# A change to a kernel

A Trainium2 kernel in Tile. Each change is traced through the code before it is run; then its result is given, and at the end why.

## The inputs

From the reference program:

~~~python
D_MODEL = 1024
BATCH = 1
SEQ = 1024
DEPTH = 1
N_MIXERS = 3
CONF_CONV_WIDTH = 31
POOL_WINDOWS = (2, 4, 8, 16)
POOL_GROUPS = len(POOL_WINDOWS)
POOL_GROUP_DIM = D_MODEL // POOL_GROUPS
SHORT_CONV_WIDTH = 3
FFN_CONV_WIDTH = 3
D_FF = 2816
RMS_EPS = 1e-6
LN_EPS = 1e-5
N_A = (DEPTH + N_MIXERS - 1) // N_MIXERS
N_B = (DEPTH + N_MIXERS - 2) // N_MIXERS
N_C = (DEPTH + N_MIXERS - 3) // N_MIXERS
kernel_name = "hybrid_interleaved_conv_pool_shortconv_trunk"
_drawn_inputs = setup_inputs
def setup_inputs(seed: int = 0) -> dict:
    key = jax.random.key(seed)
    ks = iter(jax.random.split(key, 40))
    d, f = D_MODEL, D_FF
    def nrm(shape, scale):
        return scale * jax.random.normal(next(ks), shape, jnp.float32)
    def gain(shape):
        return 1.0 + nrm(shape, 0.05)
    return {
        "x": nrm((BATCH, SEQ, d), 1.0),
        "c": nrm((BATCH, d), 1.0),
        "mod_w": nrm((DEPTH, d, 6 * d), 0.5 * d ** -0.5),
        "mod_b": nrm((DEPTH, 6 * d), 0.02),
        "norm_pre_mix": gain((DEPTH, d)),
        "norm_post_mix": gain((DEPTH, d)),
        "norm_pre_ffn": gain((DEPTH, d)),
        "norm_post_ffn": gain((DEPTH, d)),
        "a_pw1_w": nrm((N_A, d, 2 * d), d ** -0.5),
        "a_pw1_b": nrm((N_A, 2 * d), 0.02),
        "a_dw_w": nrm((N_A, CONF_CONV_WIDTH, d), CONF_CONV_WIDTH ** -0.5),
        "a_dw_b": nrm((N_A, d), 0.02),
        "a_ln_g": gain((N_A, d)),
        "a_ln_b": nrm((N_A, d), 0.02),
        "a_pw2_w": nrm((N_A, d, d), d ** -0.5),
        "a_pw2_b": nrm((N_A, d), 0.02),
        "b_group_w": nrm((N_B, POOL_GROUPS, POOL_GROUP_DIM, POOL_GROUP_DIM), POOL_GROUP_DIM ** -0.5),
        "b_group_b": nrm((N_B, d), 0.02),
        "b_scale": gain((N_B, d)),
        "c_in_w": nrm((N_C, d, 3 * d), d ** -0.5),
        "c_conv_w": nrm((N_C, SHORT_CONV_WIDTH, d), SHORT_CONV_WIDTH ** -0.5),
        "c_out_w": nrm((N_C, d, d), d ** -0.5),
        "f_up_w": nrm((DEPTH, d, 2 * f), d ** -0.5),
        "f_dw_w": nrm((DEPTH, FFN_CONV_WIDTH, 2 * f), FFN_CONV_WIDTH ** -0.5),
        "f_dw_b": nrm((DEPTH, 2 * f), 0.02),
        "f_down_w": nrm((DEPTH, f, d), f ** -0.5),
    }
def setup_inputs(seed=0):
    import zlib
    import numpy as np
    out = dict(_drawn_inputs(seed))
    spreads = {}
    factors = {'norm_pre_mix': 3.542,
     'norm_post_mix': 3.367,
     'norm_pre_ffn': 2.823,
     'norm_post_ffn': 4.145,
     'a_pw1_b': 8.0,
     'a_dw_b': 5.197,
     'a_ln_g': 3.225,
     'a_ln_b': 8.0,
     'a_pw2_b': 5.717,
     'f_dw_b': 7.528}
    for name, (base, spread) in spreads.items():
        noise = np.random.default_rng([zlib.crc32(name.encode()), seed]).standard_normal(out[name].shape)
        drawn = base * np.exp(spread * noise) if base else spread * noise
        out[name] = __import__('jax').numpy.asarray(drawn.astype(out[name].dtype))
    for name, factor in factors.items():
        out[name] = (out[name] * factor).astype(out[name].dtype)
    return out
~~~

## The kernel

This version passes the check below. Parts that the changes do not touch are left out, as marked.

~~~python
from contextlib import ExitStack
import concourse.bass as bass
import concourse.tile as tile
from concourse import mybir
from concourse.masks import make_identity
from concourse._compat import with_exitstack
F32 = mybir.dt.float32
F32R = mybir.dt.float32r
AF = mybir.ActivationFunctionType
ALU = mybir.AluOpType
PSUM = bass.MemoryType.PSUM
DRAM = bass.MemoryType.DRAM
P = 128
T = 1024
D = 1024
F = 2816
KD = D // P
NB = 2
TB = T // NB
NT = TB // P
NPAIR = F // P
CHUNKS = ((0, 12), (12, 22))
CHUNKS1 = ((0, 8), (8, 16), (16, 22))
CW = 31
POOL_TAPS = 7
SHARED = 4
PAD = CW - 1
RMS_EPS = 1e-6
LN_EPS = 1e-5
_OFF = {}
_n = 0
for _name, _w in (
    ("c", KD), ("mb_shm", KD), ("mb_scm", KD), ("mb_shf", KD), ("mb_scf", KD), ("pre_mix", KD), ("pre_ffn", KD), ("b1", 2 * KD), ("dww", KD * CW), ("dwb", KD),
    ("lng", KD), ("lnb", KD), ("fw", 2 * NPAIR * 3), ("fb", 2 * NPAIR),
):
    _OFF[_name] = _n
    _n += _w
NV = _n
@with_exitstack
def trunk_kernel(ctx, tc, x, vec, rows, mod_ch, mod_hp, w1, w2, wup, wdn, out):
    nc = tc.nc
    cst = ctx.enter_context(tc.tile_pool(name="cst", bufs=1))
    pa = ctx.enter_context(tc.tile_pool(name="pa", bufs=20))
    pu = ctx.enter_context(tc.tile_pool(name="pu", bufs=11))
    early = ctx.enter_context(ExitStack())
    pu1 = early.enter_context(tc.tile_pool(name="pu1", bufs=8, side="right"))
    pq = early.enter_context(tc.tile_pool(name="pq", bufs=3, side="right"))
    py = early.enter_context(tc.tile_pool(name="py", bufs=8, side="right"))
    pg = early.enter_context(tc.tile_pool(name="pg", bufs=1, side="right"))
    pr = ctx.enter_context(tc.tile_pool(name="pr", bufs=3))
    pw = ctx.enter_context(tc.tile_pool(name="pw", bufs=4))
    sm = ctx.enter_context(tc.tile_pool(name="sm", bufs=4))
    ps = ctx.enter_context(tc.tile_pool(name="ps", bufs=6, space=PSUM))
    pc = ctx.enter_context(tc.tile_pool(name="pc", bufs=2, space=PSUM))
    dr = ctx.enter_context(tc.tile_pool(name="dr", bufs=1, space=DRAM))
    uid = [0]
    def nm(s):
        uid[0] += 1
        return f"{s}_{uid[0]}"
    def bank():
        return ps.tile([P, 512], F32, tag="bank", name=nm("bank"))
    def cbank():
        return pc.tile([P, 512], F32, tag="cbank", name=nm("cbank"))
    def tA():
        return pa.tile([P, 2, 512], F32R, tag="A", name=nm("A"))
    def tAf():
        return pa.tile([P, 2, 512], F32, tag="A", name=nm("Af"))
    def tU():
        return pu.tile([P, PAD + 512], F32, tag="U", name=nm("U"))
    def tU1():
        return pu1.tile([P, PAD + 512], F32, tag="U1", name=nm("U1"))
    def tY():
        return py.tile([P, 1024], F32, tag="Y", name=nm("Y"))
    def small(n, tag):
        return sm.tile([P, n], F32, tag=tag, name=nm(tag))
    v = cst.tile([P, NV], F32, name="vecs")
    nc.sync.dma_start(v, vec)
    def V(name, i, n=1):
        o = _OFF[name] + i
        return v[:, o:o + n]
    ident = cst.tile([P, P], F32, name="ident")
    make_identity(nc, ident)
    ones = cst.tile([P, P], F32, name="ones")
    nc.gpsimd.memset(ones, 1.0)
    over_d = cst.tile([P, P], F32, name="over_d")
    nc.gpsimd.memset(over_d, 1.0 / D)
    first = cst.tile([P, 32], F32, name="first")
    nc.gpsimd.memset(first, 0.0)
    nc.gpsimd.memset(first[:, 0:1], 1.0)
    mhalf = cst.tile([P, 1], F32, name="mhalf")
    nc.gpsimd.memset(mhalf, -0.5)
    def rsqrt(dst, t, src, scale, eps):
        nc.gpsimd.tensor_scalar(t, src, scale, eps, op0=ALU.mult, op1=ALU.add)
        nc.gpsimd.tensor_tensor(dst, t, mhalf, op=ALU.pow)
    cz = cst.tile([P, KD, 32], F32, name="cz")
    nc.gpsimd.memset(cz, 0.0)
    nc.scalar.activation(cz[:, :, 0], V("c", 0, KD), AF.Silu)
    sh_m = cst.tile([P, KD], F32, name="sh_m")
    s_m = cst.tile([P, KD], F32, name="s_m")
    sh_f = cst.tile([P, KD], F32, name="sh_f")
    s_f = cst.tile([P, KD], F32, name="s_f")
    scb = cst.tile([P, 2, KD], F32, name="scb")
    nc.vector.tensor_scalar(scb[:, 0], V("mb_scm", 0, KD), 1.0, None, op0=ALU.add)
    nc.vector.tensor_scalar(scb[:, 1], V("mb_scf", 0, KD), 1.0, None, op0=ALU.add)
    dma = [None]
    def channel_vectors(k):
        ws = []
        for g in range(2):
            w = tAf().rearrange("p a b -> p (a b)") if k > 1 else tY()
            dma[0] = nc.sync.dma_start(w, mod_ch[k, g])
            ws.append(w)
        return ws
    def channel_partials(ws):
        bk = cbank()
        for g in range(2):
            for q in range(4):
                nc.tensor.matmul(
                    bk[32 * q:32 * q + 32, 0:256], cz[:, 4 * g + q], ws[g][:, 256 * q:256 * (q + 1)],
                    start=g == 0, stop=g == 1)
        part = tU()
        nc.scalar.copy(part[:, 0:256], bk[:, 0:256])
        return bk, part
    def channel_sums(k, bk, part):
        for g in range(2):
            nc.tensor.matmul(bk[:, 256 + g:257 + g], part[:, g * P:(g + 1) * P], ones[:, 0:1], start=True, stop=True)
        nc.vector.tensor_tensor(sh_m[:, k:k + 1], bk[:, 256:257], V("mb_shm", k), op=ALU.add)
        nc.vector.scalar_tensor_tensor(
            s_m[:, k:k + 1], bk[:, 257:258], scb[:, 0, k:k + 1], V("pre_mix", k), op0=ALU.add, op1=ALU.mult)
    def piece_loads(p, h):
        ws = []
        for q in range(4):
            w = tY()
            nc.sync.dma_start(w, mod_hp[p, h, q])
            ws.append(w)
        return ws
# ... lines 136 to 147 left out
    def into_channels(fin):
        def use(part, h):
            b = bank()
            for q in range(4):
                nc.tensor.matmul(b[:, q:q + 1], part[:, q * P:(q + 1) * P], ones[:, 0:1], start=True, stop=True)
            fin(b[:, 0:4], slice(4 * h, 4 * h + 4))
        return use
    def fin_sh(b, ks):
        nc.vector.tensor_tensor(sh_f[:, ks], b, V("mb_shf", 0, KD)[:, ks], op=ALU.add)
    def fin_s(b, ks):
        nc.vector.tensor_tensor(s_f[:, ks], b, scb[:, 1, ks], op=ALU.add)
        nc.vector.tensor_tensor(s_f[:, ks], s_f[:, ks], V("pre_ffn", 0, KD)[:, ks], op=ALU.mult)
    def row_sums(p, row, h, ws, g):
        hs = slice(h * 512, (h + 1) * 512)
        acc = tU()
        nc.gpsimd.memset(acc[:, :512], 0.0)
        nc.sync.dma_start(acc[0:1, :512], rows[row:row + 1, hs])
        for kt in range(KD):
            e = kt % 2
            nc.vector.scalar_tensor_tensor(
                acc[:, :512], ws[kt // 2][:, e * 512:(e + 1) * 512], cz[:, kt, 0:1], acc[:, :512], op0=ALU.mult, op1=ALU.add)
        def use():
            b = bank()
            nc.tensor.matmul(b, ones, acc[:, :512], start=True, stop=True)
            nc.vector.tensor_tensor(g[:, hs], b, g[:, hs], op=ALU.mult)
        return use
    def spread(row, name):
        g = (cst if name == "g_f" else pg).tile([P, D], F32, name=name)
        nc.sync.dma_start(g, rows[row:row + 1, :].to_broadcast([P, D]))
        return g
    def into_rows(row, norm_row, name):
        g = spread(norm_row, name)
        def early(part, h):
            nc.sync.dma_start(part[1:2, :512], rows[row:row + 1, h * 512:(h + 1) * 512])
        def use(part, h):
            hs = slice(h * 512, (h + 1) * 512)
            b = bank()
            nc.tensor.matmul(b, ones, part[:, :512], start=True, stop=True)
            nc.vector.tensor_tensor(g[:, hs], b, g[:, hs], op=ALU.mult)
        return g, early, use
    split_lo = [None]
    def split(dst, src, hi=nc.scalar, lo=nc.vector):
        if hi is nc.scalar:
            nc.scalar.activation(dst[:, 0], src, AF.Copy)
        else:
            hi.tensor_copy(dst[:, 0], src)
        split_lo[0] = lo.tensor_tensor(dst[:, 1], src, dst[:, 0].bitcast(F32), op=ALU.subtract)
    def weights(src, lo=nc.gpsimd):
        raw = pr.tile([P, 1024], F32, tag="raw", name=nm("raw"))
        dma[0] = nc.sync.dma_start(raw, src)
        w = pw.tile([P, 2, 1024], F32R, tag="W", name=nm("W"))
        split(w, raw, lo=lo)
        return w
    def mm3(o, l, r, start, stop):
        nc.tensor.matmul(o, l[0], r[0], start=start, stop=False)
        nc.tensor.matmul(o, l[0], r[1], start=False, stop=False)
        nc.tensor.matmul(o, l[1], r[0], start=False, stop=stop)
    def modulate_T(xs, s, sh, k, hi=nc.vector, lo=nc.vector):
        b = bank()
        for t in range(NT):
            nc.tensor.transpose(b[:, t * P:(t + 1) * P], xs[t][:, k * P:(k + 1) * P], ident)
        hf = tU()
        nc.scalar.activation(hf[:, :512], b, AF.Identity, bias=sh[:, k:k + 1], scale=s[:, k:k + 1])
        a = tA()
        split(a, hf[:, :512], hi=hi, lo=lo)
        return a
    def load_norm(b):
        xs = []
        for t in range(NT):
            xt = tY()
            nc.sync.dma_start(xt, x[b * TB + t * P:b * TB + (t + 1) * P, :])
            xs.append(xt)
        for xt in xs:
            n = small(4, "n1")
            ss, r = n[:, 0:1], n[:, 2:3]
            junk = tAf()
            nc.scalar.activation(junk.rearrange("p a b -> p (a b)"), xt, AF.Square, accum_out=ss)
            rsqrt(r, n[:, 1:2], ss, 1.0 / D, RMS_EPS)
            nc.vector.tensor_scalar(xt, xt, r, None, op0=ALU.mult)
        return xs
    u = [[None] * KD for _ in range(NB)]
    tail = cst.tile([P, KD, PAD], F32, name="tail")
    def pw1_weights(j, lo=nc.gpsimd):
        return weights(w1[j], lo), weights(w1[KD + j], lo)
    def pw1_step(bks, ws, h, k):
        sl = slice(k * P, (k + 1) * P)
        for o, w in zip(bks, ws):
            mm3(o, (w[:, 0, sl], w[:, 1, sl]), (h[:, 0], h[:, 1]), k == 0, k == KD - 1)
    def glu(b, j, bks):
        ba, bg = bks
        sg = tU()
        nc.scalar.activation(sg[:, :512], bg, AF.Sigmoid, bias=V("b1", KD + j))
        ut = tU() if b == 0 else tU1()
        u[b][j] = ut
        if b == 0:
            nc.gpsimd.memset(ut[:, :PAD], 0.0)
        else:
            nc.scalar.copy(ut[:, :PAD], tail[:, j])
        if b == 0:
            nc.vector.scalar_tensor_tensor(
                ut[:, PAD:PAD + 512], ba, V("b1", j), sg[:, :512], op0=ALU.add, op1=ALU.mult)
        else:
            nc.scalar.activation(ut[:, PAD:PAD + 512], ba, AF.Identity, bias=V("b1", j))
            nc.gpsimd.tensor_tensor(ut[:, PAD:PAD + 512], ut[:, PAD:PAD + 512], sg[:, :512], op=ALU.mult)
        if b == 0:
            nc.scalar.copy(tail[:, j], ut[:, 512:512 + PAD])
    def pw1_half(b, ws, bks, g):
        for k in range(KD):
            pw1_step(bks[g:g + 1], ws[g:g + 1], hT[b][k], k)
    def pw1(b, j, ws=None):
        if ws is None:
            ws = pw1_weights(j)
        bks = [bank(), bank()]
        for g in range(2):
            pw1_half(b, ws, bks, g)
        glu(b, j, bks)
    late = []
    def conv(b, j, on_pool=0):
        ut, acc = u[b][j], cbank()
        k0 = on_pool
        def tap(k):
            return V("dww", j * CW + k)
        nc.scalar.activation(acc, ut[:, k0:k0 + 512], AF.Identity, bias=V("dwb", j), scale=tap(k0))
        def rest():
            acp = None
            for k in range(on_pool):
                q = pq.tile([P, 512], F32, tag="Q", name=nm("Q"))
                nc.scalar.activation(q, ut[:, k:k + 512], AF.Copy, scale=tap(k))
                if acp is None:
                    acp = q
                else:
                    nc.gpsimd.tensor_tensor(acp, acp, q, op=ALU.add)
            for k in range(k0 + 1, CW):
                nc.vector.scalar_tensor_tensor(acc, ut[:, k:k + 512], tap(k), acc, op0=ALU.mult, op1=ALU.add)
            if on_pool:
                nc.vector.tensor_tensor(ut[:, :512], acc, acp, op=ALU.add)
            else:
                nc.scalar.copy(ut[:, :512], acc)
        if b == 0:
            late.append(rest)
        else:
            rest()
        return ut
# ... lines 291 to 320 left out
    def over_channels(tiles):
        bk = cbank()
        for q in range(KD):
            g = q % 4
            nc.tensor.matmul(bk[32 * g:32 * g + 32, :], first, tiles[q], start=q < 4, stop=q >= 4)
        part = tU()
        nc.vector.tensor_copy(part[:, :512], bk)
        return part
    def ln_center(cs):
        cs = [c[:, :512] for c in cs]
        mu = cbank()
        nc.tensor.matmul(mu, over_d, over_channels(cs)[:, :512], start=True, stop=True)
        sq = []
        for c in cs:
            nc.vector.tensor_tensor(c, c, mu, op=ALU.subtract)
            q = tU()
            if len(sq) % 2 == 0:
                nc.scalar.activation(q[:, :512], c, AF.Square)
            else:
                nc.vector.tensor_tensor(q[:, :512], c, c, op=ALU.mult)
            sq.append(q[:, :512])
        return cs, sq
    def ln_rstd(sq):
        part = over_channels(sq)
        bk = cbank()
        for t in range(NT):
            nc.tensor.matmul(bk[:, t:t + 1], part[:, t * P:(t + 1) * P], over_d[:, 0:1], start=True, stop=True)
        n = small(8, "ln")
        nc.vector.tensor_scalar(n[:, 0:4], bk[:, 0:4], LN_EPS, None, op0=ALU.add)
        nc.gpsimd.tensor_tensor(n[:, 4:8], n[:, 0:4], mhalf.to_broadcast([P, 4]), op=ALU.pow)
        dg = tU()[:, :512].rearrange("p (a b) -> p a b", b=P)
        nc.vector.tensor_tensor(
            dg, ident.unsqueeze(1).to_broadcast([P, NT, P]), n[:, 4:8].unsqueeze(2).to_broadcast([P, NT, P]), op=ALU.mult)
        r = cbank()
        nc.tensor.matmul(r, ones, dg.rearrange("p a b -> p (a b)"), start=True, stop=True)
        return r
    def ln_swish(cs, r):
        vs = []
        for k in range(KD):
            vf = tU()
            nc.vector.tensor_tensor(vf[:, :512], cs[k], r, op=ALU.mult)
            nc.scalar.activation(vf[:, :512], vf[:, :512], AF.Silu, bias=V("lnb", k), scale=V("lng", k))
            a = tA()
            split(a, vf[:, :512], hi=nc.vector)
            vs.append(a)
        return vs
    def pointwise2(b, vs, b2, g_m, x2d):
        xs = [tY() for _ in range(NT)]
        ns = [small(12, "n2") for _ in range(NT)]
        def evacuate(t, h, y):
            hs = slice(h * 512, (h + 1) * 512)
            nc.vector.tensor_tensor(xs[t][:, hs], y, b2[:, hs], op=ALU.add)
            nc.scalar.activation(y, xs[t][:, hs], AF.Square, accum_out=ns[t][:, h:h + 1])
            nc.vector.tensor_tensor(xs[t][:, hs], xs[t][:, hs], g_m[:, hs], op=ALU.mult)
            if h == 0:
                return
            tok = b * TB + t * P
            n = ns[t]
            r, r2 = n[:, 4:5], n[:, 9:10]
            nc.gpsimd.tensor_tensor(n[:, 2:3], n[:, 0:1], n[:, 1:2], op=ALU.add)
            rsqrt(r, n[:, 3:4], n[:, 2:3], 1.0 / D, RMS_EPS)
            x2 = xs[t]
            for i in range(2):
                hs = slice(i * 512, (i + 1) * 512)
                xt = tU()
                nc.sync.dma_start(xt[:, :512], x[tok:tok + P, hs])
                nc.vector.scalar_tensor_tensor(x2[:, hs], x2[:, hs], r, xt[:, :512], op0=ALU.mult, op1=ALU.add)
                nc.scalar.activation(xt[:, :512], x2[:, hs], AF.Square, accum_out=n[:, 5 + i:6 + i])
            nc.sync.dma_start(x2d[tok:tok + P, :], x2)
            nc.gpsimd.tensor_tensor(n[:, 7:8], n[:, 5:6], n[:, 6:7], op=ALU.add)
            rsqrt(r2, n[:, 8:9], n[:, 7:8], 1.0 / D, RMS_EPS)
            nc.vector.tensor_scalar(x2, x2, r2, None, op0=ALU.mult)
        for h in range(2):
            ys = []
            for t in range(NT):
                ys.append(bank())
            ws = []
            for q in range(4):
                ws.append(weights(w2[h, :, 1024 * q:1024 * (q + 1)]))
            def step(t, k, last):
                w = ws[k // 2]
                sl = slice((k % 2) * 512, (k % 2 + 1) * 512)
                a = vs[k]
                ts = slice(t * P, (t + 1) * P)
                mm3(ys[t], (a[:, 0, ts], a[:, 1, ts]), (w[:, 0, sl], w[:, 1, sl]), k == 0, last)
            kk = KD if h == 0 else KD // 2
            for k in range(kk):
                for t in range(NT):
                    step(t, k, k == KD - 1)
            for t in range(NT):
                for k in range(kk, KD):
                    step(t, k, k == KD - 1)
                evacuate(t, h, ys[t])
        return xs
    def modulate_block(xs, s, sh, hi=nc.vector, lo=nc.vector):
        return [modulate_T(xs, s, sh, k, hi, lo) for k in range(KD)]
    halo = cst.tile([P, 2, NPAIR, 2], F32, name="halo")
    hv = cst.tile([P, 2, NPAIR, 2], F32, name="hv")
    def up_pair(b, jj, h2, lo_eng=nc.gpsimd, whole=True):
        cv = []
        ws = [weights(wup[g * NPAIR + jj], lo_eng) for g in range(2)]
        bks = [bank(), bank()]
        for g in range(2):
            for k in range(KD):
                sl = slice(k * P, (k + 1) * P)
                mm3(bks[g], (ws[g][:, 0, sl], ws[g][:, 1, sl]), (h2[k][:, 0], h2[k][:, 1]), k == 0, k == KD - 1)
        for g in range(2):
            i = g * NPAIR + jj
            bk = bks[g]
            o = _OFF["fw"] + i
            wk = [v[:, o + q * 2 * NPAIR:o + q * 2 * NPAIR + 1] for q in range(3)]
            t = tU()
            nc.scalar.activation(t[:, :512], bk, AF.Identity, bias=V("fb", i), scale=wk[2])
            nc.vector.scalar_tensor_tensor(t[:, 1:512], bk[:, 0:511], wk[1], t[:, 1:512], op0=ALU.mult, op1=ALU.add)
            nc.vector.scalar_tensor_tensor(t[:, 2:512], bk[:, 0:510], wk[0], t[:, 2:512], op0=ALU.mult, op1=ALU.add)
            if b + 1 < NB:
                nc.scalar.copy(halo[:, g, jj, :], bk[:, 510:512])
            if b > 0:
                nc.gpsimd.tensor_tensor(t[:, 0:2], t[:, 0:2], hv[:, g, jj, :], op=ALU.add)
            cv.append(t)
        s = tU()
        nc.scalar.activation(s[:, :512], cv[0][:, :512], AF.Silu)
        nc.vector.tensor_tensor(s[:, :512], s[:, :512], cv[1][:, :512], op=ALU.mult)
        if not whole:
            return s[:, :512]
        a = tA()
        split(a, s[:, :512])
        return a
    def halo_terms(lo, hi):
        n = hi - lo
        for g in range(2):
            o = _OFF["fw"] + g * NPAIR + lo
            w0 = v[:, o:o + n]
            w1_ = v[:, o + 2 * NPAIR:o + 2 * NPAIR + n]
            h0, h1 = halo[:, g, lo:hi, 0], halo[:, g, lo:hi, 1]
            d0, d1 = hv[:, g, lo:hi, 0], hv[:, g, lo:hi, 1]
            t = sm.tile([P, NPAIR], F32, tag="ht", name=nm("ht"), bufs=2)
            nc.gpsimd.tensor_tensor(t[:, :n], w0, h0, op=ALU.mult)
            nc.gpsimd.tensor_tensor(d0, w1_, h1, op=ALU.mult)
            nc.gpsimd.tensor_tensor(d0, d0, t[:, :n], op=ALU.add)
            nc.gpsimd.tensor_tensor(d1, w0, h1, op=ALU.mult)
    def down_half(b, ci, h, hid, yacc, lo_eng, ns=None, done=None, before_last=None):
        lo, hi = CHUNKS[ci]
        n = hi - lo
        last = done is not None
        ys = [bank() for _ in range(NT)]
        np_ = n // 2
        def evacuate(t):
            hs = slice(h * 512, (h + 1) * 512)
            if ci == 0:
                nc.scalar.copy(yacc[t][:, hs], ys[t])
            else:
                nc.vector.tensor_tensor(yacc[t][:, hs], ys[t], yacc[t][:, hs], op=ALU.add)
                nc.scalar.activation(ys[t], yacc[t][:, hs], AF.Square, accum_out=ns[t][:, h:h + 1])
                nc.vector.tensor_tensor(yacc[t][:, hs], yacc[t][:, hs], g_f[:, hs], op=ALU.mult)
        group = []
        for q in range(np_):
            group.append((q, weights(wdn[h, :, (lo // 2 + q) * 1024:(lo // 2 + q + 1) * 1024], lo_eng)))
            if last and q == np_ - 2:
                continue
            if before_last and q == np_ - 1:
                before_last()
            for t in range(NT):
                ts = slice(t * P, (t + 1) * P)
                for qq, ww in group:
                    for e in range(2):
                        kk = 2 * qq + e
                        a = hid[kk]
                        sl = slice(e * 512, (e + 1) * 512)
                        mm3(ys[t], (a[:, 0, ts], a[:, 1, ts]), (ww[:, 0, sl], ww[:, 1, sl]), kk == 0, kk == n - 1)
                if q == np_ - 1:
                    evacuate(t)
                    if last:
                        done(t)
            group = []
    def hid_pair(sa, sb, a11, odd):
        T1, T2 = slice(0, 256), slice(256, 512)
        c = slice(256, 512) if odd else T1
        nc.scalar.activation(a11[:, 0, c], sa[:, T1], AF.Copy)
        nc.vector.tensor_tensor(a11[:, 1, c], sa[:, T1], a11[:, 0, c].bitcast(F32), op=ALU.subtract)
        a2 = tA()
        split(a2, sb)
        f = [tU()[:, :512] for _ in range(2)]
        G = nc.gpsimd
        G.tensor_tensor(f[0][:, T1], sa[:, T2], sb[:, T2], op=ALU.add)
        G.tensor_tensor(f[1][:, T1], sa[:, T1], sa[:, T2], op=ALU.subtract)
        G.tensor_tensor(f[0][:, T2], f[0][:, T1], sa[:, T1], op=ALU.subtract)
        G.tensor_tensor(f[1][:, T2], sb[:, T1], f[0][:, T2], op=ALU.subtract)
        ss = [tA(), tA()]
        for a, x in zip(ss, f):
            split(a, x, lo=G)
        def at(a, o):
            return lambda t: (a[:, 0, o + t * P:o + (t + 1) * P], a[:, 1, o + t * P:o + (t + 1) * P])
        return {
            "A11": at(a11, 256 if odd else 0), "A12": at(a2, 0), "A22": at(a2, 256),
            "S1": at(ss[0], 0), "S2": at(ss[0], 256), "S3": at(ss[1], 0), "S4": at(ss[1], 256)}
    def mm3g(o, l, r, start, stop, group):
        nc.tensor.matmul(o, l[0], r[0], start=start, stop=False, skip_group_check=group)
        nc.tensor.matmul(o, l[0], r[1], start=False, stop=False, skip_group_check=group)
        nc.tensor.matmul(o, l[1], r[0], start=False, stop=stop, skip_group_check=group)
    def down_raw(lo, n):
        raws = []
        for p in range(0, n // 2, 2):
            w = min(2, n // 2 - p)
            r = {}
            for f in range(2):
                for h in range(2):
                    k = lo + f * (n // 2) + p
                    t = pn.tile([P, 1024], F32, tag="R", name=nm("R"))
                    nc.sync.dma_start(t[:, :w * 512], wdn[h, :, k * 512:(k + w) * 512])
                    r[f, h] = t[:, :w * 512]
            raws.append((p, w, r))
        return raws
    def down_strassen(ci, lo, n, ops, raws, yacc, ns=None, done=None):
        last = done is not None
        D1, D2 = slice(0, 512), slice(512, 1024)
        X, Z, Q = [[bank() for _ in range(2)] for _ in range(3)]
        def accumulate(o, t, ds, first):
            y = yacc[t][:, ds]
            if first and ci == 0:
                nc.scalar.copy(y, o)
            else:
                nc.vector.tensor_tensor(y, o, y, op=ALU.add)
        def final(t, h, junk):
            if last:
                hs = slice(h * 512, (h + 1) * 512)
                nc.scalar.activation(junk, yacc[t][:, hs], AF.Square, accum_out=ns[t][:, h:h + 1])
                nc.vector.tensor_tensor(yacc[t][:, hs], yacc[t][:, hs], g_f[:, hs], op=ALU.mult)
        def operand(src, w, lo_eng):
            W = pw.tile([P, 2, 1024], F32R, tag="W", name=nm("W"))
            split(W[:, :, :w * 512], src, lo=lo_eng)
            return W
        V, G = nc.vector, nc.gpsimd
        def sweep(name, src, banks, start, group, lo_eng, by_token=False):
            ws = []
            for i, (p, w, r) in enumerate(raws):
                W = operand(src(i), w, lo_eng)
                ws.append((p, w, W))
                if by_token:
                    continue
                for e in range(w):
                    for t in range(2):
                        mm3g(banks[t], ops[p + e][name](t), (W[:, 0, e * 512:(e + 1) * 512], W[:, 1, e * 512:(e + 1) * 512]),
                             start and p + e == 0, p + e == n // 2 - 1, group)
            if by_token:
                for t in range(2):
                    for p, w, W in ws:
                        for e in range(w):
                            mm3g(banks[t], ops[p + e][name](t), (W[:, 0, e * 512:(e + 1) * 512], W[:, 1, e * 512:(e + 1) * 512]),
                                 start and p + e == 0, p + e == n // 2 - 1, group)
                    by_token(t)
        def combine(out, a, b):
            V.tensor_tensor(out, a, b, op=ALU.subtract)
        sweep("A11", lambda i: raws[i][2][0, 0], X, True, True, V)
        for t in range(2):
            accumulate(X[t], t, D1, True)
        sweep("A12", lambda i: raws[i][2][1, 0], Z, True, False, G)
        for p, w, r in raws:
            combine(r[0, 0], r[0, 1], r[0, 0])
            t = pn.tile([P, 1024], F32, tag="R", name=nm("R"))[:, :w * 512]
            combine(t, r[1, 1], r[0, 0])
            r["B2"] = t
        for t in range(2):
            accumulate(Z[t], t, D1, False)
            final(t, 0, Z[t])
        sweep("S2", lambda i: raws[i][2]["B2"], X, False, True, V)
        for t in range(2):
            accumulate(X[t], t + 2, D1, True)
        for p, w, r in raws:
            combine(r[0, 1], r[1, 1], r[0, 1])
        sweep("S3", lambda i: raws[i][2][0, 1], Q, True, True, V)
        for t in range(2):
            accumulate(Q[t], t + 2, D2, True)
        for p, w, r in raws:
            combine(r[1, 0], r[1, 0], r["B2"])
        sweep("S1", lambda i: raws[i][2][0, 0], X, False, True, G)
        for t in range(2):
            accumulate(X[t], t + 2, D2, False)
            final(t + 2, 1, tU()[:, :512])
        def end(banks, dt, ds, h):
            def f(t):
                accumulate(banks[t], t + dt, ds, dt == 0)
                final(t + dt, h, banks[t])
                if last:
                    done(t + dt)
            return f
        sweep("A22", lambda i: raws[i][2][1, 0], Q, False, True, V, end(Q, 2, D1, 0))
        sweep("S4", lambda i: raws[i][2][1, 1], X, False, True, V if last else G, end(X, 0, D2, 1))
    def finish(b, yacc, ns, x2d):
        def done(t):
            tok = b * TB + t * P
            x2 = [tU()[:, :512] for h in range(2)]
            n = ns[t]
            r = n[:, 4:5]
            for h in range(2):
                nc.sync.dma_start(x2[h], x2d[tok:tok + P, h * 512:(h + 1) * 512])
            nc.gpsimd.tensor_scalar(n[:, 2:3], n[:, 0:1], 1.0 / D, RMS_EPS, op0=ALU.mult, op1=ALU.add)
            rsqrt(r, n[:, 3:4], n[:, 1:2], 1.0 / D, n[:, 2:3])
            for h in range(2):
                hs = slice(h * 512, (h + 1) * 512)
                y = yacc[t][:, hs]
                if h == 0 and t + 2 < NT:
                    nc.scalar.mul(y, y, r)
                    nc.gpsimd.tensor_tensor(y, y, x2[h], op=ALU.add)
                else:
                    nc.vector.scalar_tensor_tensor(y, y, r, x2[h], op0=ALU.mult, op1=ALU.add)
                nc.sync.dma_start(out[tok:tok + P, hs], y)
        return done
    G, DV = nc.gpsimd, nc.vector
    hT = [[None] * KD for _ in range(NB)]
    xs = load_norm(0)
# ... lines 632 to 661 left out
    for j in range(1, KD):
# ... lines 663 to 674 left out
        if j >= KD - 2:
            pieces()
        cs0.append(conv(0, j, POOL_TAPS))
        if j >= SHARED:
            pw1(1, j, ws)
# ... lines 680 to 686 left out
    x2d = dr.tile([T, D], F32, name="x2d")
    zs = [ln_norm(cs0, t) for t in range(2)]
    j = SHARED - 2
    ws, bks = pw1_weights(j), [bank(), bank()]
    pw1_half(1, ws, bks, 0)
    zs += [ln_norm(cs0, t) for t in range(2, NT)]
    pw1_half(1, ws, bks, 1)
    glu(1, j, bks)
    pieces()
    vs = ln_back(zs)
    while todo or loaded or parts:
        pieces()
    issue.close()
    xs = pointwise2(0, vs, b2, g_m, x2d)
    pw1(1, SHARED - 1)
    h2 = modulate_block(xs, s_f, sh_f)
    after = split_lo[0]
    hid = [up_pair(0, jj, h2) for jj in range(*CHUNKS[0])]
    yacc = [tY() for _ in range(NT)]
    for h in range(2):
        down_half(0, 0, h, hid, yacc, G)
    with tc.issue_after(after.ins):
        cs1 = [conv(1, j) for j in range(KD)]
    hid, gf = [], []
    for i, jj in enumerate(range(*CHUNKS[1])):
        hid.append(up_pair(0, jj, h2))
        if i in (4, 6):
            h = i // 2 - 2
            gf.append(row_sums(3, 1, h, piece_loads(3, h), g_f))
        if i == 7:
            cm, sq = ln_center(cs1)
        if i == 8:
            r = ln_rstd(sq)
    halo_terms(0, NPAIR)
    for f in gf:
        f()
    ns = [small(8, "n3") for _ in range(NT)]
    down_half(0, 1, 0, hid, yacc, G, ns)
    vs = ln_swish(cm, r)
    xs = pointwise2(1, vs, b2, g_m, x2d)
    ready, h2 = [], []
    down_half(
        0, 1, 1, hid, yacc, DV, ns, ready.append, lambda: h2.extend(modulate_block(xs, s_f, sh_f)))
    for t in ready:
        finish(0, yacc, ns, x2d)(t)
    early.close()
    pn = ctx.enter_context(tc.tile_pool(name="pn", bufs=10, side="right", reuse_waits="tile"))
    yacc = [pn.tile([P, 1024], F32, tag="yacc", name=nm("yacc"), bufs=NT) for _ in range(NT)]
    for ci, (lo, hi) in enumerate(CHUNKS1):
        n = hi - lo
        ops, a11 = [], None
        raws = None
        for p in range(n // 2):
            sa = up_pair(1, lo + p, h2, DV, whole=False)
            sb = up_pair(1, lo + n // 2 + p, h2, DV, whole=False)
            if p % 2 == 0:
                a11 = tA()
            ops.append(hid_pair(sa, sb, a11, p % 2))
            if p == n // 2 - 2:
                raws = down_raw(lo, n)
        last = ci == len(CHUNKS1) - 1
        ns = [small(8, "n3") for _ in range(NT)] if last else None
        down_strassen(ci, lo, n, ops, raws, yacc, ns, finish(1, yacc, ns, x2d) if last else None)
def _layout(i):
    import numpy as np
    def f(name):
        return np.asarray(i[name])
    def ch(a):
        a = np.asarray(a)
        n = a.shape[-1] // P
        a = a.reshape(-1, n, P)
        return a.transpose(2, 0, 1).reshape(P, -1)
    dww = f("a_dw_w")[0]
    dww = dww.reshape(CW, KD, P).transpose(2, 1, 0).reshape(P, KD * CW)
    mb = f("mod_b")[0].reshape(6, D)
    vec = np.concatenate([
        ch(f("c")), ch(mb[0]), ch(mb[1]), ch(mb[3]), ch(mb[4]), ch(f("norm_pre_mix")), ch(f("norm_pre_ffn")), ch(f("a_pw1_b")), dww, ch(f("a_dw_b")),
        ch(f("a_ln_g")), ch(f("a_ln_b")), ch(f("f_dw_w")[0]), ch(f("f_dw_b")),
    ], axis=1)
    rows = np.stack([
        mb[2], mb[5], f("a_pw2_b")[0], f("norm_post_mix")[0], f("norm_post_ffn")[0]])
    mw = f("mod_w")[0].reshape(KD, P, 6, D)
    mch = mw[:, :, 0:2].reshape(2, 4, P, 2, KD, P).transpose(4, 0, 2, 1, 3, 5).reshape(KD, 2, P, 1024)
    mhp = mw[:, :, 2:6].reshape(4, 2, P, 4, 2, 512).transpose(3, 4, 0, 2, 1, 5).reshape(4, 2, 4, P, 1024)
    def cols(w):
        k, n = w.shape
        return w.reshape(k // P, P, n // P, P).transpose(2, 1, 0, 3).reshape(n // P, P, k)
    def halves(w):
        k = w.shape[0]
        return w.reshape(k // P, P, 2, 512).transpose(2, 1, 0, 3).reshape(2, P, k // P * 512)
    return {
        "x": f("x")[0], "vec": vec, "rows": rows, "mod_ch": mch, "mod_hp": mhp, "w1": cols(f("a_pw1_w")[0]),
        "w2": halves(f("a_pw2_w")[0]), "wup": cols(f("f_up_w")[0]), "wdn": halves(f("f_down_w")[0]),
    }
def kernel(**inputs):
# ... lines 782 to 786 left out
    for name, a in _layout(inputs).items():
        a = np.ascontiguousarray(a)
        arrays[f"in_{name}"] = a
        args.append(nc.dram_tensor(f"in_{name}", a.shape, mybir.dt.from_np(a.dtype), kind="ExternalInput").ap())
    o = nc.dram_tensor("out_0", (T, D), F32, kind="ExternalOutput").ap()
# ... lines 792 to 796 left out
~~~

## The check

Each version is built for the chip and then run in the instruction-level simulator with its race detector on. The run must end, and the outputs must be finite and agree with the reference within bounds. A version can fail by a data race, a semaphore race, a deadlock, NaN or inf, wrong values, a read of memory that it has not written, or a refusal by the build. The simulator fills memory that was never written with NaN and refuses most reads of bytes that still belong to an earlier tile. Tile gives a tile its slot at its first write; tiles of one tag take their slots in the order in which the code first writes them, while other ready work may be reordered; a deadlock over slots is found when the kernel is built.

## Change 1, to the kernel above

~~~diff
--- before.py
+++ after.py
@@ -19,9 +19,12 @@
 TB = T // NB
 NT = TB // P
 NPAIR = F // P
-CHUNKS = ((0, 12), (12, 22))
+NSTD = 10
+NSEP = 14
+CHUNKS0 = ((10, 18), (18, 22))
 CHUNKS1 = ((0, 8), (8, 16), (16, 22))
 CW = 31
+POOL_TAPS1 = 9
 POOL_TAPS = 7
 SHARED = 4
 PAD = CW - 1
@@ -42,14 +45,15 @@
     cst = ctx.enter_context(tc.tile_pool(name="cst", bufs=1))
     pa = ctx.enter_context(tc.tile_pool(name="pa", bufs=20))
     pu = ctx.enter_context(tc.tile_pool(name="pu", bufs=11))
-    early = ctx.enter_context(ExitStack())
-    pu1 = early.enter_context(tc.tile_pool(name="pu1", bufs=8, side="right"))
-    pq = early.enter_context(tc.tile_pool(name="pq", bufs=3, side="right"))
-    py = early.enter_context(tc.tile_pool(name="py", bufs=8, side="right"))
-    pg = early.enter_context(tc.tile_pool(name="pg", bufs=1, side="right"))
     pr = ctx.enter_context(tc.tile_pool(name="pr", bufs=3))
     pw = ctx.enter_context(tc.tile_pool(name="pw", bufs=4))
     sm = ctx.enter_context(tc.tile_pool(name="sm", bufs=4))
+    top = ctx.enter_context(ExitStack())
+    right = ctx.enter_context(ExitStack())
+    py = top.enter_context(tc.tile_pool(name="py", bufs=8))
+    pu1 = right.enter_context(tc.tile_pool(name="pu1", bufs=8, side="right"))
+    pq = right.enter_context(tc.tile_pool(name="pq", bufs=3, side="right"))
+    pg = right.enter_context(tc.tile_pool(name="pg", bufs=1, side="right"))
     ps = ctx.enter_context(tc.tile_pool(name="ps", bufs=6, space=PSUM))
     pc = ctx.enter_context(tc.tile_pool(name="pc", bufs=2, space=PSUM))
     dr = ctx.enter_context(tc.tile_pool(name="dr", bufs=1, space=DRAM))
@@ -78,6 +82,7 @@
     def V(name, i, n=1):
         o = _OFF[name] + i
         return v[:, o:o + n]
+    vec_ = V
     ident = cst.tile([P, P], F32, name="ident")
     make_identity(nc, ident)
     ones = cst.tile([P, P], F32, name="ones")
@@ -92,7 +97,7 @@
     def rsqrt(dst, t, src, scale, eps):
         nc.gpsimd.tensor_scalar(t, src, scale, eps, op0=ALU.mult, op1=ALU.add)
         nc.gpsimd.tensor_tensor(dst, t, mhalf, op=ALU.pow)
-    cz = cst.tile([P, KD, 32], F32, name="cz")
+    cz = pg.tile([P, KD, 32], F32, name="cz")
     nc.gpsimd.memset(cz, 0.0)
     nc.scalar.activation(cz[:, :, 0], V("c", 0, KD), AF.Silu)
     sh_m = cst.tile([P, KD], F32, name="sh_m")
@@ -208,6 +213,8 @@
             nc.tensor.transpose(b[:, t * P:(t + 1) * P], xs[t][:, k * P:(k + 1) * P], ident)
         hf = tU()
         nc.scalar.activation(hf[:, :512], b, AF.Identity, bias=sh[:, k:k + 1], scale=s[:, k:k + 1])
+        if hi is None:
+            return hf[:, :512]
         a = tA()
         split(a, hf[:, :512], hi=hi, lo=lo)
         return a
@@ -226,7 +233,7 @@
             nc.vector.tensor_scalar(xt, xt, r, None, op0=ALU.mult)
         return xs
     u = [[None] * KD for _ in range(NB)]
-    tail = cst.tile([P, KD, PAD], F32, name="tail")
+    tail = pg.tile([P, KD, PAD], F32, name="tail")
     def pw1_weights(j, lo=nc.gpsimd):
         return weights(w1[j], lo), weights(w1[KD + j], lo)
     def pw1_step(bks, ws, h, k):
@@ -459,40 +466,22 @@
             nc.gpsimd.tensor_tensor(d0, w1_, h1, op=ALU.mult)
             nc.gpsimd.tensor_tensor(d0, d0, t[:, :n], op=ALU.add)
             nc.gpsimd.tensor_tensor(d1, w0, h1, op=ALU.mult)
-    def down_half(b, ci, h, hid, yacc, lo_eng, ns=None, done=None, before_last=None):
-        lo, hi = CHUNKS[ci]
+    def down_spill(lo, hi, h, hid, lo_eng, yd):
         n = hi - lo
-        last = done is not None
         ys = [bank() for _ in range(NT)]
-        np_ = n // 2
-        def evacuate(t):
-            hs = slice(h * 512, (h + 1) * 512)
-            if ci == 0:
-                nc.scalar.copy(yacc[t][:, hs], ys[t])
-            else:
-                nc.vector.tensor_tensor(yacc[t][:, hs], ys[t], yacc[t][:, hs], op=ALU.add)
-                nc.scalar.activation(ys[t], yacc[t][:, hs], AF.Square, accum_out=ns[t][:, h:h + 1])
-                nc.vector.tensor_tensor(yacc[t][:, hs], yacc[t][:, hs], g_f[:, hs], op=ALU.mult)
-        group = []
-        for q in range(np_):
-            group.append((q, weights(wdn[h, :, (lo // 2 + q) * 1024:(lo // 2 + q + 1) * 1024], lo_eng)))
-            if last and q == np_ - 2:
-                continue
-            if before_last and q == np_ - 1:
-                before_last()
+        for q in range(n // 2):
+            ww = weights(wdn[h, :, (lo // 2 + q) * 1024:(lo // 2 + q + 1) * 1024], lo_eng)
             for t in range(NT):
                 ts = slice(t * P, (t + 1) * P)
-                for qq, ww in group:
-                    for e in range(2):
-                        kk = 2 * qq + e
-                        a = hid[kk]
-                        sl = slice(e * 512, (e + 1) * 512)
-                        mm3(ys[t], (a[:, 0, ts], a[:, 1, ts]), (ww[:, 0, sl], ww[:, 1, sl]), kk == 0, kk == n - 1)
-                if q == np_ - 1:
-                    evacuate(t)
-                    if last:
-                        done(t)
-            group = []
+                for e in range(2):
+                    kk = 2 * q + e
+                    a = hid[kk]
+                    sl = slice(e * 512, (e + 1) * 512)
+                    mm3(ys[t], (a[:, 0, ts], a[:, 1, ts]), (ww[:, 0, sl], ww[:, 1, sl]), kk == 0, kk == n - 1)
+                if q == n // 2 - 1:
+                    y = tU()[:, :512]
+                    nc.scalar.copy(y, ys[t])
+                    nc.sync.dma_start(yd[t * P:(t + 1) * P, h * 512:(h + 1) * 512], y)
     def hid_pair(sa, sb, a11, odd):
         T1, T2 = slice(0, 256), slice(256, 512)
         c = slice(256, 512) if odd else T1
@@ -518,6 +507,87 @@
         nc.tensor.matmul(o, l[0], r[0], start=start, stop=False, skip_group_check=group)
         nc.tensor.matmul(o, l[0], r[1], start=False, stop=False, skip_group_check=group)
         nc.tensor.matmul(o, l[1], r[0], start=False, stop=stop, skip_group_check=group)
+    def both_operands(h2, xs, keep):
+        V, G = nc.vector, nc.gpsimd
+        spare = [pat.tile([P, 2, 512], F32R, tag="AT", name=nm("AT")) for _ in range(8)]
+        def operand(x, lo):
+            a = spare.pop() if spare else tA()
+            split(a, x, lo=lo)
+            return a
+        B = {"B11": h2[:4], "B21": h2[4:], "B22": [], "B1": [], "B2": [], "B3": [], "B4": []}
+        for k in range(4):
+            h11, h21 = h2[k].bitcast(F32), h2[k + 4].bitcast(F32)
+            x12 = modulate_T(xs, s_f, sh_f, k, hi=None)
+            nc.sync.dma_start(keep[k], x12)
+            x22 = modulate_T(xs, s_f, sh_f, k + 4, hi=None)
+            B["B22"].append(operand(x22, V))
+            t1, t2, t3, t4 = [tU()[:, :512] for _ in range(4)]
+            V.tensor_tensor(t1, x12, h11[:, 0], op=ALU.subtract)
+            V.tensor_tensor(t1, t1, h11[:, 1], op=ALU.subtract)
+            G.tensor_tensor(t3, x22, x12, op=ALU.subtract)
+            V.tensor_tensor(t2, x22, t1, op=ALU.subtract)
+            G.tensor_tensor(t4, h21[:, 0], t2, op=ALU.subtract)
+            G.tensor_tensor(t4, t4, h21[:, 1], op=ALU.add)
+            for n, x, lo in (("B1", t1, V), ("B2", t2, V), ("B3", t3, V), ("B4", t4, G)):
+                B[n].append(operand(x, lo))
+        return B
+    def up_both(jj, B, hd):
+        V, G = nc.vector, nc.gpsimd
+        L, H = slice(0, 512), slice(512, 1024)
+        raw = []
+        for g in range(2):
+            r = pr.tile([P, 1024], F32, tag="raw", name=nm("raw"))
+            nc.sync.dma_start(r, wup[g * NPAIR + jj])
+            raw.append(r)
+        rg, rv = raw
+        def operand(src, lo):
+            n = src.shape[1]
+            W = pw.tile([P, 2, 1024], F32R, tag="W", name=nm("W"))
+            split(W[:, :, :n], src, lo=lo)
+            return lambda o: lambda k: (W[:, 0, o + k * P:o + (k + 1) * P], W[:, 1, o + k * P:o + (k + 1) * P])
+        w1_ = operand(rg, V)
+        r12 = pr.tile([P, 1024], F32, tag="raw", name=nm("raw"))
+        G.tensor_tensor(r12[:, L], rv[:, L], rv[:, H], op=ALU.add)
+        G.tensor_tensor(r12[:, H], r12[:, L], rg[:, L], op=ALU.subtract)
+        w2_ = operand(r12, V)
+        G.tensor_tensor(rv[:, L], rg[:, L], rv[:, L], op=ALU.subtract)
+        w3_ = operand(rv, G)
+        G.tensor_tensor(rg[:, H], rg[:, H], r12[:, H], op=ALU.subtract)
+        w4_ = operand(rg[:, H], V)
+        ug, uv = [pm.tile([P, 1024], F32, tag=t, name=nm(t)) for t in ("ug", "uv")]
+        X, Z, Q = bank(), bank(), bank()
+        def product(o, w, Bs, start, group):
+            for k in range(4):
+                mm3g(o, w(k), (Bs[k][:, 0], Bs[k][:, 1]), start and k == 0, k == 3, group)
+        def add(y, o):
+            V.tensor_tensor(y, o, y, op=ALU.add)
+        product(X, w1_(0), B["B11"], True, True)
+        nc.scalar.copy(ug[:, L], X)
+        product(Z, w1_(512), B["B21"], True, False)
+        add(ug[:, L], Z)
+        product(X, w2_(512), B["B2"], False, True)
+        nc.scalar.copy(uv[:, L], X)
+        product(Q, w3_(0), B["B3"], True, True)
+        nc.scalar.copy(uv[:, H], Q)
+        product(X, w2_(0), B["B1"], False, True)
+        add(uv[:, H], X)
+        product(Q, w3_(512), B["B4"], False, True)
+        add(uv[:, L], Q)
+        product(X, w4_(0), B["B22"], False, True)
+        nc.scalar.copy(ug[:, H], X)
+        cv = []
+        for g, u_ in ((1, uv), (0, ug)):
+            i = g * NPAIR + jj
+            o = _OFF["fw"] + i
+            wk = [v[:, o + q * 2 * NPAIR:o + q * 2 * NPAIR + 1] for q in range(3)]
+            t = pm.tile([P, 1024], F32, tag="tv" if g else "tg", name=nm("t"))
+            nc.scalar.activation(t, u_, AF.Identity, bias=vec_("fb", i), scale=wk[2])
+            V.scalar_tensor_tensor(t[:, 1:], u_[:, :1023], wk[1], t[:, 1:], op0=ALU.mult, op1=ALU.add)
+            V.scalar_tensor_tensor(t[:, 2:], u_[:, :1022], wk[0], t[:, 2:], op0=ALU.mult, op1=ALU.add)
+            cv.append(t)
+        nc.scalar.activation(cv[1], cv[1], AF.Silu)
+        G.tensor_tensor(cv[1], cv[1], cv[0], op=ALU.mult)
+        nc.sync.dma_start(hd, cv[1])
     def down_raw(lo, n):
         raws = []
         for p in range(0, n // 2, 2):
@@ -531,13 +601,13 @@
                     r[f, h] = t[:, :w * 512]
             raws.append((p, w, r))
         return raws
-    def down_strassen(ci, lo, n, ops, raws, yacc, ns=None, done=None):
+    def down_strassen(new, lo, n, ops, raws, yacc, ns=None, done=None):
         last = done is not None
         D1, D2 = slice(0, 512), slice(512, 1024)
         X, Z, Q = [[bank() for _ in range(2)] for _ in range(3)]
         def accumulate(o, t, ds, first):
             y = yacc[t][:, ds]
-            if first and ci == 0:
+            if first and new:
                 nc.scalar.copy(y, o)
             else:
                 nc.vector.tensor_tensor(y, o, y, op=ALU.add)
@@ -577,7 +647,7 @@
         sweep("A12", lambda i: raws[i][2][1, 0], Z, True, False, G)
         for p, w, r in raws:
             combine(r[0, 0], r[0, 1], r[0, 0])
-            t = pn.tile([P, 1024], F32, tag="R", name=nm("R"))[:, :w * 512]
+            t = pn2.tile([P, 1024], F32, tag="R2", name=nm("R2"))[:, :w * 512]
             combine(t, r[1, 1], r[0, 0])
             r["B2"] = t
         for t in range(2):
@@ -701,52 +771,78 @@
     pw1(1, SHARED - 1)
     h2 = modulate_block(xs, s_f, sh_f)
     after = split_lo[0]
-    hid = [up_pair(0, jj, h2) for jj in range(*CHUNKS[0])]
-    yacc = [tY() for _ in range(NT)]
+    yd = dr.tile([TB, D], F32, name="yd")
+    hd = {}
+    def spill(jj):
+        x = up_pair(0, jj, h2, whole=False)
+        hd[0, jj] = dr.tile([P, 512], F32, name=f"hd_{jj}")
+        nc.sync.dma_start(hd[0, jj], x)
+    hid, gf = [], []
+    for jj in range(NSTD):
+        hid.append(up_pair(0, jj, h2))
+        if jj in (6, 8):
+            h = jj // 2 - 3
+            gf.append(row_sums(3, 1, h, piece_loads(3, h), g_f))
     for h in range(2):
-        down_half(0, 0, h, hid, yacc, G)
+        down_spill(0, NSTD, h, hid, G, yd)
     with tc.issue_after(after.ins):
-        cs1 = [conv(1, j) for j in range(KD)]
-    hid, gf = [], []
-    for i, jj in enumerate(range(*CHUNKS[1])):
-        hid.append(up_pair(0, jj, h2))
-        if i in (4, 6):
-            h = i // 2 - 2
-            gf.append(row_sums(3, 1, h, piece_loads(3, h), g_f))
-        if i == 7:
-            cm, sq = ln_center(cs1)
-        if i == 8:
-            r = ln_rstd(sq)
-    halo_terms(0, NPAIR)
+        cs1 = [conv(1, j, POOL_TAPS1) for j in range(KD)]
     for f in gf:
         f()
-    ns = [small(8, "n3") for _ in range(NT)]
-    down_half(0, 1, 0, hid, yacc, G, ns)
+    spill(NSTD)
+    cm, sq = ln_center(cs1)
+    spill(NSTD + 1)
+    r = ln_rstd(sq)
     vs = ln_swish(cm, r)
     xs = pointwise2(1, vs, b2, g_m, x2d)
-    ready, h2 = [], []
-    down_half(
-        0, 1, 1, hid, yacc, DV, ns, ready.append, lambda: h2.extend(modulate_block(xs, s_f, sh_f)))
-    for t in ready:
-        finish(0, yacc, ns, x2d)(t)
-    early.close()
-    pn = ctx.enter_context(tc.tile_pool(name="pn", bufs=10, side="right", reuse_waits="tile"))
-    yacc = [pn.tile([P, 1024], F32, tag="yacc", name=nm("yacc"), bufs=NT) for _ in range(NT)]
-    for ci, (lo, hi) in enumerate(CHUNKS1):
-        n = hi - lo
-        ops, a11 = [], None
-        raws = None
-        for p in range(n // 2):
-            sa = up_pair(1, lo + p, h2, DV, whole=False)
-            sb = up_pair(1, lo + n // 2 + p, h2, DV, whole=False)
-            if p % 2 == 0:
-                a11 = tA()
-            ops.append(hid_pair(sa, sb, a11, p % 2))
-            if p == n // 2 - 2:
-                raws = down_raw(lo, n)
-        last = ci == len(CHUNKS1) - 1
-        ns = [small(8, "n3") for _ in range(NT)] if last else None
-        down_strassen(ci, lo, n, ops, raws, yacc, ns, finish(1, yacc, ns, x2d) if last else None)
+    right.close()
+    pat = right.enter_context(tc.tile_pool(name="pat", bufs=8, side="right", reuse_waits="tile"))
+    keep = [dr.tile([P, 512], F32, name=f"keep_{k}") for k in range(4)]
+    B = both_operands(h2, xs, keep)
+    for jj in range(NSTD + 2, NSEP):
+        spill(jj)
+    halo_terms(0, NSEP)
+    top.close()
+    pm = top.enter_context(tc.tile_pool(name="pm", bufs=2, reuse_waits="tile"))
+    for jj in range(NSEP, NPAIR):
+        d = dr.tile([P, 1024], F32, name=f"hd_{jj}")
+        up_both(jj, B, d)
+        for b in range(2):
+            hd[b, jj] = d[:, b * 512:(b + 1) * 512]
+    top.close()
+    right.close()
+    pn = top.enter_context(tc.tile_pool(name="pn", bufs=8, reuse_waits="tile"))
+    pn2 = right.enter_context(tc.tile_pool(name="pn2", bufs=3, side="right", reuse_waits="tile"))
+    def whole_down(b, chunks, tile_of, new):
+        yacc = [pn2.tile([P, 1024], F32, tag="yacc", name=nm("yacc"), bufs=NT) for _ in range(NT)]
+        if not new:
+            for t in range(NT):
+                nc.sync.dma_start(yacc[t], yd[t * P:(t + 1) * P, :])
+        for ci, (lo, hi) in enumerate(chunks):
+            n = hi - lo
+            ops, a11, raws = [], None, None
+            for p in range(n // 2):
+                if p == max(0, n // 2 - 2):
+                    raws = down_raw(lo, n)
+                sa, sb = tile_of(lo + p), tile_of(lo + n // 2 + p)
+                if p % 2 == 0:
+                    a11 = tA()
+                ops.append(hid_pair(sa, sb, a11, p % 2))
+            last = ci == len(chunks) - 1
+            ns = [small(8, "n3") for _ in range(NT)] if last else None
+            down_strassen(new and ci == 0, lo, n, ops, raws, yacc, ns, finish(b, yacc, ns, x2d) if last else None)
+    def reload(src):
+        x = tU()[:, :512]
+        nc.sync.dma_start(x, src)
+        return x
+    whole_down(0, CHUNKS0, lambda jj: reload(hd[0, jj]), False)
+    h2 = []
+    for k in range(4):
+        a = tA()
+        split(a, reload(keep[k]))
+        h2.append(a)
+    h2 += B["B22"]
+    whole_down(1, CHUNKS1, lambda jj: up_pair(1, jj, h2, DV, whole=False) if jj < NSEP else reload(hd[1, jj]), True)
 def _layout(i):
     import numpy as np
     def f(name):
~~~

### Trace

1. Hunks in diff order.
   - Constants: `NSTD=10`, `NSEP=14`, `CHUNKS0`, `POOL_TAPS1=9`.
   - Pools: `py` moves to the left stack under `top`; `pu1`, `pq`, `pg` go under `right`.
   - `cz` and `tail` move from `cst` to `pg`; `vec_` is an alias of `V`.
   - `modulate_T` with `hi=None` returns the fp32 tile.
   - `down_half` becomes `down_spill`, which writes DRAM `yd`.
   - `both_operands` and `up_both` are new (tags `AT`, `raw`, `W`, `ug`, `uv`, `tg`, `tv`, banks X, Z, Q).
   - `down_strassen` takes `new`; its extra tile goes to `pn2`, tag `R2`.
   - The main sequence is rewritten, with `pat`, `pm`, `pn`, `pn2` entered after closes of `right` and `top`.

2. Space. `cz` (1024 B) and `tail` (960 B) only change pools. Left `py` is 8 × 4096 = 32768 B; `pm` is 4 tags × 2 × 4096 = 32768 B and `pn` is 8 × 4096 = 32768 B, so both fit its place. On the right, `pat` is 32768 B against about 33.7 KB before (`pu1` 17408, `pq` 6144, `pg` about 10176 with two spread rows). `pn2` is 3 × 4096 + 4 × 4096 = 28672 B. There is no growth.

3. Are `cz`, `tail`, `g_m`, `b2` or the `pu1` tiles read after the first `right.close()`? `row_sums` reads `cz` at `jj` 6 and 8; `ln_swish(cm, r)` and `pointwise2(1, ...)` are traced before the close. This closes.

4. Convolution with nine taps on Pool. `acc` starts from `ut[:, 9:521]` with `tap(9)`; k = 0..8 go through `Q`, k = 10..30 through the vector engine, and `ut[:, :512] = acc + acp`. All 31 taps are counted once. `acp` holds one of three `Q` slots while two rotate. The Pool operands are SBUF tiles. Right.

5. Algebra of `up_both`. With A11, A12 the gate halves and A21, A22 the value halves, `r12` holds S1 = A21+A22 and S2 = S1−A11, `rv[:, L]` holds A11−A21, `rg[:, H]` holds A12−S2. The operands are T1 = B12−B11, T2 = B22−T1, T3 = B22−B12 and B4 = B21−T2.
   - `ug[:, L]` = P1+P2.
   - X = P1+P6 is copied to `uv[:, L]`, which later gains Q = P7−P4.
   - `uv[:, H]` = P7, plus X = P1+P6+P5.
   - X plus P3 gives `ug[:, H]`.
   All four quadrants are those of the Winograd form. X accumulates over `start=False` passes after a read in between, which the Trainium skill allows for a synchronised read, and no other group starts in X's own bank.

6. Halo. Pairs 0..9 and 10..13 go through `up_pair(0, ...)`, which writes `halo`; `halo_terms(0, NSEP)` covers 0..13, and `up_pair(1, jj)` runs only for `jj < NSEP`. Pairs 14..21 are convolved over all 1024 tokens at once. This closes.

7. Tag `A`, 20 slots. `h2` takes 8 and `hid` 10, so 18. Later `h2` 8 plus `vs` 8 is 16. In `both_operands`, 20 operands are made and 8 come from `spare`, leaving 12 in `A`; 8 + 12 = 20, which just fits.

8. Which operands land in `spare`? `spare.pop() if spare else tA()` runs in this order: for k = 0, `B22`, `B1`, `B2`, `B3`, `B4`; for k = 1, `B22`, `B1`, `B2`. Then `spare` is empty. So `B22[0]` and `B22[1]` are `AT` tiles in `pat`; `B22[2]` and `B22[3]` are in `pa`.

9. Are those two needed after `pat` is closed? `pat = right.enter_context(...)`; after the `up_both` loop come `top.close()` and `right.close()`, and `pn2` is entered on the same side. After `whole_down(0, ...)`, `h2 += B["B22"]` makes them `h2[4]` and `h2[5]`, and `up_pair(1, jj, h2, ...)` reads them as moving operands in `mm3` for k = 4 and 5, for every jj in 0..13. The reads are real and come after the close.

10. Do the bytes meet? `pat` has eight 4096 B slots and `pn2` seven such tiles (four `yacc`, three `R2`) at the same side's edge, so only one end slot of `pat` stays uncovered. Eight `AT` tiles fill eight slots, and two of them are still live, so at least one of `B22[0]`, `B22[1]` lies under a `pn2` tile. In first-write order they are about the first and the sixth; the sixth is under `pn2` from either direction.

11. What does the new tile do? `pn2` has `reuse_waits="tile"`, so a `pn2` tile takes those bytes once the earlier tile is released, and a tile's release depends on all its accessors. Those accessors include the matmuls of `up_pair(1, ...)`. The covering `yacc` or `R2` of `whole_down(0, ...)` must therefore wait for them.

12. Could `up_pair(1, ...)` run early and undo this? Its `bank()` tiles are first written after those of `whole_down(0)`. That call takes six banks for chunk (10, 18) and six for (18, 22), out of six slots. The first six are freed by `accumulate` and `combine`-fed sweeps: `accumulate` adds into `yacc[t]`, and `sweep("S2", ...)` needs the `R2` tile. So banks of chunk two need chunk one's `yacc` and `R2`, and the banks of `up_pair(1)` follow those. If a `yacc` tile lacks a slot, an X bank is not freed; if an `R2` tile lacks a slot, X stays open. Either way the covering tile waits for the `up_pair(1)` matmuls, which wait for banks, which wait for that tile.

13. A bank need not be the only chain: `tU()` in `final(t + 2, 1, tU()[:, :512])` is first written by an activation that reads `yacc`, and the `U` tiles of `up_pair(1)` come later in that tag. Both orders point the same way.

14. Remaining places. `down_raw` uses at most 8 `R` tiles for n = 8 or 6 and 4 for n = 4, within `bufs=8`. `R2` needs at most 2 of 3. `yd` is fully written by `down_spill` for both halves before the reload. `keep` is written for k = 0..3. In `up_both`, `raw` uses three slots and `W` four per pair, with no cycle. These close.

15. Finding. The certain fault is the use of `B22[0]` and `B22[1]` beyond the life of `pat`, covered by `pn2`. With releases that depend on every accessor, this is a slot cycle found when the kernel is built. Were the release instead taken at the close, the late matmuls would read bytes of `yacc` or `R2`, a foreign-data read. The first is the likelier result, so the forecast is a deadlock.

Verdict before the run: it deadlocks (chance of passing: 4 in 100).

### Result

The version deadlocked.

~~~text
DeadlockException: Deadlock detected!
Tile raw_1070_6815 (needed by I-6816, InstDMACopy from kernel.py::202) is waiting for a slot of tag 'raw' of pool 'pr' (bufs=3); all of that tag's slots are held by raw_1059_6737, raw_1061_6742, raw_1068_6810.
Tile R_1000_6464 (needed by I-6465, InstDMACopy from kernel.py::600) is waiting for a slot of tag 'R' of pool 'pn' (bufs=8); all of that tag's slots are held by R_953_6163, R_954_6165, R_955_6167, R_956_6169, R_957_6171, R_958_6173, R_959_6175, R_960_6177.
Tile A_1018_6510 (needed by I-6513, InstActivation from kernel.py::196) is waiting for a slot of tag 'A' of pool 'pa' (bufs=20); all of that tag's slots are held by A_1006_6476, A_1007_6479, A_1010_6488, A_1011_6489, A_1014_6500, A_1017_6509, A_780_4843, A_793_4883, A_941_6127, A_944_6136, A_945_6137, A_948_6148, A_951_6157, A_952_6158, A_964_6186, A_967_6195, A_968_6196, A_971_6207, A_974_6216, A_975_6217.
If the tiles on a line above must be live at the same time, raise bufs= for their tag or give some of them another tag.
  line 888, in kernel: with tile.TileContext(nc, schedule_with_timeline_sim=True) as tc:
~~~

## Trying a fix

Steps 8 to 12 found it. `A_780` and `A_793` are the only two `B22` tiles in `pa`; `R_1000` opens chunk (18, 22), whose predecessor holds `R_953` to `R_960`; `raw_1070` belongs to `up_pair(1, ...)`. All of `B22` must outlive `pat`, so it belongs in `pa`.

~~~diff
--- before.py
+++ after.py
@@ -521,5 +521,7 @@
             nc.sync.dma_start(keep[k], x12)
             x22 = modulate_T(xs, s_f, sh_f, k + 4, hi=None)
-            B["B22"].append(operand(x22, V))
+            b22 = tA()
+            split(b22, x22, lo=V)
+            B["B22"].append(b22)
             t1, t2, t3, t4 = [tU()[:, :512] for _ in range(4)]
             V.tensor_tensor(t1, x12, h11[:, 0], op=ALU.subtract)
~~~

The eight `AT` tiles now hold only `B1` to `B4` for k = 0 and 1, last read by `up_both`, so `pn2` waits for nothing later. Tag `A` still peaks at 8 + 4 + 8 = 20. In `whole_down(0, ...)`, four `B22` tiles beside chunk one's fourteen make 18, and chunk two can wait. The tightest place left is 8 + 14 in `whole_down(1, ...)`, eased as before by the early release of `a11`. A hidden second fault remains possible. Chance of passing: 86 in 100.

The patched version passed the check.

The run confirms that with all of `B22` in `pa` the build orders the kernel and the outputs agree; the patched version was not run on a chip. It does not settle which `pn2` tile was blocked. The patch cures the fault and gives up no part of the change: `spare` still takes eight operands. Storing `x22` for `B22[0]` and `B22[1]` in DRAM, as `keep` does for `x12`, would be another place to mend.

## Why change 1 failed

The deciding rule comes from the code and from Tile's release rule: `reuse_waits="tile"` lets a new pool take a closed pool's bytes once the tiles there are released, and a release depends on every accessor, those traced after the close included. Before the change, `modulate_block` took all of `h2` from `tA()`, in `pa`, which stays open to the end, so no late reader touched the place that `pn` took after `early.close()`.

On a chip. The build stops while the instructions are being ordered, so no program exists and nothing reaches a chip.

The trace in hindsight. The forecast of a deadlock was right. Steps 8 to 11 decided it, and they hold: the order of `spare.pop()` puts two `B22` tiles in `pat`, they are read after its close, and the release waits for every accessor. Step 12 named banks as the way back into the cycle; the message lists no bank, and shows tag `A` instead, where A_1018 stands ahead of the rebuilt `h2`. The bank chain stays unconfirmed, though the same wait carries it. The result settles step 15's alternative, a foreign-data read: the build stopped first. Whether `yacc` or `R2` is the blocked tile is still open. Steps 2 and 3 touch `g_m` and `b2`, whose creation is in left-out lines; the cause does not rest on them. The trace named no second fault, and the patched version showed none.

To carry over. When a change hands out tiles from a pool that will be closed and replaced in place, list the last reader of each tile. A reader closes a cycle when it can run only after work that needs a replacing tile on the same bytes, for example because it queues behind that work for a slot of a shared tag.
